# A change to a kernel

A Trainium2 kernel in raw Bass. Each change is traced through the code before it is run; then its result is given, and at the end why.

## The inputs

From the reference program:

~~~python
D_MODEL = 1024
BATCH = 1
SEQ = 512
DEPTH = 1
GRID_W = 64
N_MEM = 256
HEAD_DIM = 64
NA_HEADS = 6
NA_WIDTH = NA_HEADS * HEAD_DIM
NA_WIN_ROWS = 8
NA_WIN_COLS = 16
RW_HEADS = 6
RW_WIDTH = RW_HEADS * HEAD_DIM
DECAY_LORA = 64
AAA_LORA = 64
GATE_LORA = 128
MEM_HEADS = 4
MEM_WIDTH = MEM_HEADS * HEAD_DIM
N_BRANCH = 3
N_EXPERTS = 16
EC_CAPACITY = 2
EXPERT_FF = 2 * D_MODEL
RMS_EPS = 1e-6
GN_EPS = 64e-5
IN_WIDTHS = (NA_WIDTH, NA_WIDTH, NA_WIDTH, RW_WIDTH, RW_WIDTH, RW_WIDTH, DECAY_LORA, AAA_LORA, GATE_LORA, MEM_WIDTH, D_MODEL, D_MODEL, D_MODEL)
D_IN = sum(IN_WIDTHS)
CHUNK = 64
MIX_A_WIDTH = D_MODEL // 2
MIX_B_WIDTH = D_MODEL - MIX_A_WIDTH
A_GROUPS = 8
A_GROUP_DIM = MIX_A_WIDTH // A_GROUPS
A_BLOCK = 128
B_HEADS = 8
B_HEAD_DIM = MIX_B_WIDTH // B_HEADS
B_LEFT_CHUNKS = 8
B_BAND = (B_LEFT_CHUNKS + 1) * CHUNK
REL_CLIP = 128
PEER_HEADS = 8
PEER_NKEYS = 128
PEER_EXPERTS = PEER_NKEYS * PEER_NKEYS
PEER_QDIM = 256
PEER_HALF = PEER_QDIM // 2
EPS = 1e-6
def setup_inputs(seed=0):
    out = dict(first_inputs(seed))
    for name, value in second_inputs(seed + 1).items():
        if name != "x":
            out[name + "_2"] = value
    return out
def setup_inputs(seed=0):
    import zlib
    import numpy as np
    out = dict(_drawn_inputs(seed))
    spreads = {}
    factors = {'norm_mix_g': 3.11,
     'norm_mem_g': 8.0,
     'na_rpb': 5.493,
     'rw_mu_w': 7.635,
     'rw_w2': 2.843,
     'rw_a0': 3.193,
     'rw_k_k': 27.675,
     'rw_k_a': 4.714,
     'rw_ln_g': 23.326,
     'rw_ln_b': 18.137,
     'norm_ffn_g': 3.375,
     'ln_mix_g_2': 3.97,
     'gmlp_norm_g_2': 20.282,
     'q_norm_g_2': 8.0,
     'k_norm_g_2': 8.0,
     'rel_bias_2': 24.149,
     'ln_ffn_g_2': 64.0,
     'gmlp_b_s_2': 3.545}
    for name, (base, spread) in spreads.items():
        noise = np.random.default_rng([zlib.crc32(name.encode()), seed]).standard_normal(out[name].shape)
        drawn = base * np.exp(spread * noise) if base else spread * noise
        out[name] = jnp.asarray(drawn.astype(out[name].dtype))
    for name, factor in factors.items():
        out[name] = (out[name] * factor).astype(out[name].dtype)
    return out
~~~

## The kernel

This version passes the check below. Parts that the changes do not touch are left out, as marked.

~~~python
import itertools
import math
# ... lines 3 to 9 stand in the diff
    0, 128, 256, 512, 896, 960, 992, 1280, 1792, 1920, 2432, 2560, 2688, 2696)
(K_MIX, K_MEM, K_FFN, K_MIX2, K_FFN2, K_MU, K_MUWA, K_W0, K_A0, K_KK, K_KA, K_RK, K_LNG, K_LNB, K_QN, K_KN, K_END) = (
    0, 8, 16, 24, 32, 40, 58, 60, 66, 72, 75, 78, 81, 84, 87, 88, 89)
BASE = 16512
# ... lines 14 to 19 stand in the diff
class Counts:
    def __init__(self):
        self.point, self.total, self.strict = {}, {}, False
    def set(self, name, sem, n):
        if not self.strict:
            assert self.point.get(name, (sem,))[0] is sem, name
            self.point[name] = (sem, n)
class Engine:
    def __init__(self, e, counts, sem):
        self.e, self.c, self.sems, self.seen = e, counts, sem, {}
        self.sem, self.n, self.link = None, 0, None
    def signals(self, name):
        self.sem, self.n = self.sems[name], 0
    def wait_ge(self, *names):
        for name in names:
            if name in self.c.point:
                self.at_least(*self.c.point[name])
            else:
                assert not self.c.strict, name
    def at_least(self, sem, n):
        if self.seen.get(id(sem), 0) < n:
            self.e.wait_ge(sem, n)
            self.seen[id(sem)] = n
    def own(self):
        if self.n:
            self.at_least(self.sem, self.n if self.link is None else self.link)
    def done(self, inst, name=None):
        inst.then_inc(self.sem, 1)
        self.n += 1
        if name is not None:
            self.mark(name)
    def mark(self, name):
        self.c.set(name, self.sem, self.n)
    def dma(self, out, in_, sem, name):
        s = self.sems[sem]
# ... lines 55 to 64 stand in the diff
        i = self.e.matmul(out, l, r, start=st, stop=sp, skip_group_check=True)
        if name is not None:
            self.done(i, name)
    def tr(self, out, in_, ident, name=None):
        i = self.e.transpose(out, in_, ident[0:in_.shape[0], 0:in_.shape[0]])
        if name is not None:
            self.done(i, name)
# ... lines 72 to 77 left out
class Lanes(Engine):
    def tt(self, o, a, b, op, name=None, free=False):
        free or self.own()
        self.done(self.e.tensor_tensor(o, a, b, op), name)
    def ts(self, o, a, s1, op, s2=None, op2=None, name=None, free=False):
        free or self.own()
        if op2 is None:
            self.done(self.e.tensor_scalar(o, a, s1, None, op), name)
        else:
            self.done(self.e.tensor_scalar(o, a, s1, s2, op, op2), name)
    def stt(self, o, a, sc, b, o0, o1, name=None, free=False):
        free or self.own()
        self.done(self.e.scalar_tensor_tensor(out=o, in0=a, scalar=sc, in1=b, op0=o0, op1=o1), name)
    def cp(self, o, a, name=None, free=False):
        free or self.own()
        self.done(self.e.tensor_copy(o, a), name)
# ... lines 94 to 102 left out
    def ttr(self, o, a, b, scale, start, o0, o1, acc, name=None, free=False):
        free or self.own()
        self.done(self.e.tensor_tensor_reduce(out=o, in0=a, in1=b, scale=scale, scalar=start, op0=o0, op1=o1, accum_out=acc), name)
# ... lines 106 to 118 left out
    def act(self, o, a, f, name=None, **k):
        self.own()
        self.done(self.e.activation(o, a, f, **k), name)
# ... lines 122 to 124 left out
    def next(self, tag="", skip=0):
        self.n += skip
        n, k = self.n, len(self.ids)
        self.n += 1
        before = [(self.name, n - k)] if n >= k else list(self.first)
        return self.ids[n % k], (self.name, n), before
def bc(ap, n):
    return ap.to_broadcast(list(ap.shape[:-1]) + [n])
def pair(ap):
    return ap.rearrange("p (a b) -> p a b", a=2)
# ... lines 135 to 141 stand in the diff
        names = "abcd"[:len(shape)]
        return a.rearrange("p (" + " ".join(names) + ") -> p " + " ".join(names), **dict(zip(names, shape)))
    def A(name, off, *shape, dt=F32):
        assert D0 + off + int(np.prod(shape)) <= O_TAIL, (name, off, shape)
        return T(name, D0 + off, *shape, dt=dt)
    def L(name, off, *shape, dt=F32):
        return T(name, O_TAIL + off, *shape, dt=dt)
# ... lines 149 to 154 stand in the diff
    small = T("small", O_SMALL, 192)
    ring = [T(f"ring{i}", O_RING + 2048 * (NS - 1 - i), 2048) for i in range(NS)]
    X = T("x", O_X, 4, 1024)
    def col(k, n=1):
        return cols[:, k:k + n]
    def row3(ap, n):
        return ap.rearrange("p (a b) -> p a b", a=1).to_broadcast([128, n, ap.shape[-1]])
# ... lines 162 to 211 left out
        dv.tt(lo, w, hi.bitcast(F32), SUB, name=("wlo", n))
# ... lines 213 to 215 left out
    def pe_start(pe):
        pe.signals("pe_in")
        for i2 in range(2):
            for c in range(8):
                pe.wait_ge("ident", ("xn_a", 2 * i2), ("xn_a", 2 * i2 + 1))
# ... lines 221 to 294 left out
    def po_start(po):
        po.signals("pool_rw")
        po.fill(small[:, 8:9], 1.0, name="one_a")
        po.wait_ge(("hlo", 7), ("tr_h", 7))
# ... lines 299 to 312 left out
        turn = Turn("fill", FB, [("evict_in", 10)])
# ... lines 314 to 329 left out
        for _ in range(MEM_LAG):
# ... lines 331 to 337 left out
        for half in range(2):
# ... lines 339 to 367 left out
        for _ in range(MEM_LAG - 2):
            yield
        turn = Turn("fill", FB)
        turn.n = 38
# ... lines 372 to 378 left out
    def ac_filler(ac):
        turn = Turn("fill", FB)
        free = [None, None]
        for m in range(35):
# ... lines 383 to 390 left out
            if free[q] is not None:
                ac.wait_ge(free[q])
# ... lines 393 to 396 left out
            if 6 <= m < 9:
# ... lines 398 to 403 left out
                if free[q] is not None:
                    ac.wait_ge(free[q])
# ... lines 406 to 415 left out
        ac.act(sc, sc, ACT.Sqrt, name="mem_std")
        for _ in range(MEM_LAG - 1):
# ... lines 418 to 425 left out
        for half in range(2):
# ... lines 427 to 463 left out
        before = iter(())
# ... lines 465 to 473 left out
        for _ in before:
# ... lines 475 to 488 left out
        b, use, before = turn.next()
# ... lines 490 to 506 left out
    def ac_prep(ac, turn, d):
        ac.signals(f"act_rw{d}")
        gone = 0
        def upto(n):
            nonlocal gone
            step, gone = n - gone, n
# ... lines 513 to 534 left out
        b, use, _ = turn.next()
# ... lines 536 to 541 left out
        ac.act(T5, T5, ACT.Exp, scale=-DECAY, name=("e0", d))
        ac.act(T3, T4, ACT.Exp, scale=DECAY, name=("e1", d))
        ac.act(T4, T4, ACT.Exp, scale=-DECAY, name=("e2", d))
# ... lines 545 to 547 left out
    def dv_prep(dv, turn, d):
# ... lines 549 to 552 left out
        def upto(n):
            nonlocal gone
            step, gone = n + 2 * d - gone, n + 2 * d
# ... lines 556 to 573 left out
        turn.next(skip=5)
# ... lines 575 to 578 left out
        dv.tt(T5, T4, T3, SUB, name=("e0_in", d))
# ... lines 580 to 586 left out
        dv.tt(K, K, P1, MUL, name=("k_new", d))
# ... lines 588 to 594 left out
        dv.tt(T2, T2, T1, MUL, name=("b_vec", d))
# ... lines 596 to 619 left out
    def po_prep(po, d):
        if d == 0:
            po.wait_ge(("evict_in", 10), ("proj", 10))
        else:
            po.wait_ge(("y_ps", 0, 7), ("state", 0, 7))
        po.fill(SS[0], 0.0, name=("zero_state", d))
# ... lines 626 to 638 left out
    def pe_matrix(pe, turn, d, j):
# ... lines 640 to 656 left out
        for n, src in enumerate((None, T2, K, VV)):
# ... lines 658 to 682 left out
        for n in range(1, 6):
# ... lines 684 to 691 left out
            for g in range(2):
                b, use, before = turn.next()
                pe.wait_ge(("x", d, j, n, g), ("tt", d, j, n - 1, g), *before)
                for i in range(3):
                    for q in range(2):
                        x, tt = X1[HALF[1 - q], 3 * g + i, :], TT[HALF[1 - q], 3 * g + i, :]
                        last = (i, q) == (2, 1)
# ... lines 699 to 702 left out
        b, use, before = turn.next()
# ... lines 704 to 721 left out
        b, use, before = turn.next()
# ... lines 723 to 758 left out
        b, use, _ = turn.next()
# ... lines 760 to 771 left out
        b, use, _ = turn.next()
# ... lines 773 to 789 left out
        for _ in range(4):
# ... lines 791 to 795 left out
        level(dv, BT[1], slice(0, 6), 1, M4, name=("masked", d, j, 1))
# ... lines 797 to 825 left out
    def pe_chunks(pe, turn, d, j):
        M4, ATok, At, U0 = bufs(j)
        for q in range(2):
# ... lines 829 to 832 left out
            for e in range(2):
                b, use, before = turn.next()
                pe.wait_ge(("at", d, j, q), ("state", d, n - 1) if n else ("zero_state", d), *before)
# ... lines 836 to 909 left out
        for _ in range(6):
# ... lines 911 to 937 left out
        turn = Turn("pb", PB, [("evict_in", 10), ("hlo", 7)])
# ... lines 939 to 944 left out
        turn = Turn("pb", PB)
# ... lines 946 to 951 left out
        turn = Turn("pb", PB)
# ... lines 953 to 960 left out
    def halve(dv, src, hi, lo, name=None):
        dv.cp(hi, src)
        dv.tt(lo, src, hi.bitcast(F32), SUB, name=name)
# ... lines 964 to 1019 left out
        ps, use, before = out_bank(("var",))
# ... lines 1021 to 1058 left out
        ps, use, _ = out_bank(("var",))
# ... lines 1060 to 1080 left out
        ac.act(N5, lg, ACT.Sigmoid, name="sig_g")
# ... lines 1082 to 1089 left out
        st, tt = mid_turns()
# ... lines 1091 to 1125 left out
        st, tt = mid_turns()
# ... lines 1127 to 1159 left out
        st, tt = mid_turns()
# ... lines 1161 to 1205 left out
    def ac_btile(ac, m, tile, taken, n0=0):
# ... lines 1207 to 1240 left out
        turn = Turn("out", list(range(8)), MID_END)
# ... lines 1242 to 1251 left out
        turn = Turn("wo", list(range(7)), [("out", 23)])
# ... lines 1253 to 1291 left out
        turn = Turn("out", list(range(8)))
# ... lines 1293 to 1315 left out
        turn = Turn("wo", list(range(7)))
# ... lines 1317 to 1337 left out
    def ac_norm(ac, i, junk, sq, col0=0, of=None):
# ... lines 1339 to 1342 left out
        ac.act(q, q, ACT.Sqrt, name=(sq, "std", i))
# ... lines 1344 to 1397 left out
        return next(n for n in range(192) if n not in EXTRA and turn_of(n) == r)
# ... lines 1399 to 1416 left out
    def po_moe(po):
        po.signals("pool_moe")
        for i in range(4):
            po.wait_ge(("xn1", i))
            po.dma(h_dram.rearrange("(a p) f -> p a f", p=128)[:, i, :], XN1[:, i, :], f"h_stored{i // 2}", ("h_stored", i))
        for c in range(8):
            if c == 0:
                po.wait_ge("route_end", ("h_stored", 1), ("h_stored", 3))
            if c == 1:
                po.wait_ge(("moe", 3))
            if c >= 2:
                po.wait_ge(("x_ps", c - 2))
# ... lines 1429 to 1434 left out
        for _ in range(5):
# ... lines 1436 to 1440 left out
        for _ in range(3):
# ... lines 1442 to 1519 left out
        for n, src in enumerate((top, idxf)):
# ... lines 1521 to 1533 left out
        dv.cp(ii8, ti8, name="route_end")
# ... lines 1535 to 1570 left out
    def ac_moe(ac):
        ac.signals("act_moe")
        ac.wait_ge("logits")
        ac.act(lgt, lgt, ACT.Exp, name="exp_r")
        xt = Turn("moe_x", XBK)
        xt.next()
        b, use, _ = xt.next()
# ... lines 1578 to 1581 left out
        for c in range(8):
# ... lines 1583 to 1598 left out
            for n in range(2):
                ac.wait_ge(("down_ps", c))
                if c >= 2:
                    ac.wait_ge(("put_ps", c - 2, 3, 1))
# ... lines 1603 to 1609 stand in the diff
    gate_sq, gate_sp = M("gate_sq", 14336, 512), [M(f"gate_sp{i}", 14848 + 512 * i, 512) for i in range(2)]
    QT = [M("query0", 4096, 16, 256), M("query1", 23600, 16, 256)]
    sk = M("sub_keys", 8192, 16, 128)
    k2_, v2 = M("k_2", 10240, 4, 512), M("v_2", 12288, 4, 512)
    gT, aT = M("g_t", 14336, 8, 256), M("a_t", 16384, 8, 256)
    uv, fT = M("gate_uv", 18432, 2, 2, 512), M("f_t", 18432, 8, 256)
    ws = M("w_s", 20480, 8, 128)
    cand, rowb = M("cand", 21504, 256), M("row_gain", 21760, 1024)
# ... lines 1618 to 1626 left out
    TILES = 22
    Q0, K0, V0, GV0, GU0, O0, P0 = 0, 2, 4, 6, 8, 10, 14
# ... lines 1629 to 1636 left out
    def sp_tile2(sp, s):
        if s < NS:
            sp.wait_ge(("moe", (186, 186, 191)[s]))
        elif s < 13:
            sp.wait_ge(("w2lo", s - NS))
        elif s < 15:
            sp.wait_ge(("used", 8))
        elif s < 17:
            sp.wait_ge(("used", 27 - s))
        else:
            sp.wait_ge(("used", s - 2))
        sem = f"early{s - 13}" if s in (13, 14) else f"ring{(s + 1) % NS if s < 13 else s % 2}"
        sp.dma(place2(s), I["wt2"][SEQ[s] if s < 10 else s % TILES], sem, ("tile2", s))
# ... lines 1650 to 1652 left out
    def sp_first(sp):
# ... lines 1654 to 1679 left out
        sp.dma(sk, I["skT"].rearrange("p (a b) -> p a b", a=16), "sub_keys", "sub_keys")
        sp_tile2(sp, 15)
# ... lines 1682 to 1687 stand in the diff
        for m in range(6):
            sp_tile2(sp, TILES + m)
        sp.wait_ge(("xg", 3))
        sp.dma(rowb, I["rows"][:, 1024:2048], "row_gain", ("ffn_g", 1))
        sp_bias(sp, 0)
        sp_bias(sp, 1)
        for m in range(6, 9):
            sp_tile2(sp, TILES + m)
        for h in range(2, 8):
            sp_bias(sp, h)
            if h < 5:
# ... lines 1699 to 1704 stand in the diff
        yield from ((("q", j), 2 + j) for j in range(2))
        yield ("out", 5), 6
        yield from ((("k", j), 4 + j) for j in range(2))
        for t in range(8):
            yield from ((("s", t, e), 2 * (t % 2) + e) for e in range(2))
        yield from ((("t", t), 4 + t % 2) for t in range(8))
        yield from ((key, b) for key, b in ((("out", 6), 7), (("out", 7), 6), (("out", 8), 7), (("o", 0), 6), (("out", 9), 6), (("o", 1), 7),
# ... lines 1712 to 1726 left out
    def pe_first(pe, few):
# ... lines 1728 to 1760 left out
        def rows_of_query(i):
            b, use, before = few.next()
            w = w8(place2(P0))
            pe.wait_ge(("tile2", P0), ("f_t", i, 0), ("f_t", i, 1), *before)
# ... lines 1765 to 1856 left out
        b, use, before = few.next()
        w = w8(place2(P0 + 1))
        pe.wait_ge(("tile2", P0 + 1), ("f_t", 1, 0), ("f_t", 1, 1), *before)
# ... lines 1860 to 1866 left out
    def ac_first(ac, few):
        ac.signals("act_mix2")
        sc = st8[:, 8:10]
        def out(s):
# ... lines 1871 to 1874 left out
            ac.wait_ge(("used", s), "n_inv")
# ... lines 1876 to 1879 left out
        def high(s):
            ac.wait_ge(("tile2", s), ("used", s - 2))
# ... lines 1882 to 1895 left out
        ac.act(W2S[1][0], w8(place2(1)), ACT.Copy, name=("w2hi", 1))
# ... lines 1897 to 1941 left out
        ac.act(sc, sc, ACT.Sqrt, name=("gv_std", 0))
# ... lines 1943 to 1951 left out
        ac.act(q, q, ACT.Sqrt, name=("x3", "std", 0))
# ... lines 1953 to 1959 left out
        def rows_of_query(i):
            b, use, _ = few.next()
            ac.wait_ge(("used", P0) if i else ("qrow_ps", 0))
# ... lines 1963 to 1971 left out
        def scores(h):
            b, use, _ = few.next()
            ac.wait_ge(("score_ps", 0, h))
# ... lines 1975 to 1981 left out
        for half in (1, 0):
# ... lines 1983 to 1987 left out
        ac.act(q, q, ACT.Sqrt, scale=1.0 / 1024, bias=EPS_C, name=("x3", "std", 1))
        ac.wait_ge(("x3", "inv", 1))
# ... lines 1990 to 1993 left out
        b, use, _ = few.next()
        ac.wait_ge(("used", P0 + 1))
# ... lines 1996 to 2000 left out
    def dv_first(dv, few):
# ... lines 2002 to 2021 left out
        def head_norm(x):
# ... lines 2023 to 2027 left out
            dv.ts(hs, hs, 1.0 / 64, MUL, 1e-6, ADD, name=("qk_var", 0, x))
        def head_scale(x):
            dv.wait_ge(("qk_std", 0, x))
            dv.recip(hs, hs)
            for j in range(2):
                wj = qk[:, j, x, :].rearrange("p (a b) -> p a b", b=64)
# ... lines 2034 to 2039 stand in the diff
        moe_add(1)
        gained(1)
# ... lines 2042 to 2111 left out
        for half in range(2):
# ... lines 2113 to 2119 left out
        for half in range(2):
# ... lines 2121 to 2127 left out
        dv.ts(q, q, 1.0 / 1024, MUL, 1e-6, ADD, name=("x3", "var", 0))
        dv.wait_ge(("x3", "std", 0))
        dv.recip(q, q)
        dv.ts(XN[0], X[:, 0, :], q, MUL, name=("xn3", 0))
        ps, use, _ = FIRST["f", 0, 1]
        dv.wait_ge(("f_ps0", 0, 1))
        for x in range(4):
            c = 4 + x
# ... lines 2136 to 2142 stand in the diff
                dv.wait_ge(("x3", "std", 1))
                dv.recip(q, q, name=("x3", "inv", 1))
        dv.wait_ge(("ffn_g", 0))
        dv.tt(XN[0], XN[0], rowb, MUL, name=("xn3g", 0))
        for _ in head:
            pass
        dv.wait_ge(("f_ps0", 1, 1))
        dv.tt(XN[1], XN[1], rowb, MUL, name=("xn3g", 1))
        few.next(skip=6)
    UNITS = [(h, j) for h in range(8) for j in range(2)]
    def pe_pass(pe, p, turn, wide):
# ... lines 2154 to 2158 left out
        def project(m):
            b, use, before = wide.next()
            pe.wait_ge(("tile2", TILES * p + m), ("g", p, 5), ("g", p, 7), *before)
# ... lines 2162 to 2165 left out
        for _ in range(4):
# ... lines 2167 to 2227 left out
        for m in range(O0, P0):
            b, use, before = turn.next()
            w = w8(place2(TILES * p + m))
            for j in range(2):
                pe.wait_ge(("tile2", TILES * p + m), ("aT", p, 7), ("aG", p, 1), *before)
# ... lines 2233 to 2247 left out
    def ac_pass(ac, p, turn, wide):
# ... lines 2249 to 2251 left out
        def out(m, dst, f, done, between=()):
            b, use, _ = wide.next()
            yield
            for f_ in between:
# ... lines 2256 to 2262 stand in the diff
        a, b_ = 2 * p, 2 * p + 1
        ac.wait_ge(("t_ps2", 0, 7))
        for j, i in enumerate((a, b_)):
            ac.wait_ge(("x_block", i))
            ac.act(JK, X[:, i, :], ACT.Square, scale=1.0 / 32, accum_out=small[:, 186 + j:187 + j])
        yield
        for j, i in enumerate((a, b_)):
# ... lines 2270 to 2276 left out
        def features(name, src, dst, kcol):
            for c2 in range(4):
                b, use, _ = turn.next()
                if c2 % 2 == 0:
                    ac.wait_ge((src, p, c2))
# ... lines 2282 to 2297 left out
        for j in range(2):
            b, use, _ = turn.next()
            ac.wait_ge(("qk_ps", p, 1, j))
            ac.act(k2_[:, :, 128 * (2 * p + j):128 * (2 * p + j) + 128], PS[b].rearrange("p (a b) -> p a b", a=4), ACT.Copy,
                   scale=col(K_KN), name=use)
# ... lines 2303 to 2356 left out
        ac.act(q, q, ACT.Sqrt, name=("x3_both", "std", p))
# ... lines 2358 to 2362 left out
    def dv_pass(dv, p, turn, wide):
# ... lines 2364 to 2382 left out
        def features(name, src, dst, kcol):
            for c2 in range(4):
                b, use, _ = turn.next()
                if c2 % 2:
                    dv.wait_ge((src, p, c2))
# ... lines 2388 to 2392 left out
        def head_norm(x):
# ... lines 2394 to 2396 left out
            dv.wait_ge(("used", O0))
# ... lines 2398 to 2474 left out
        for m in range(O0, P0):
# ... lines 2476 to 2478 left out
            dv.wait_ge(("used", TILES * p + m))
# ... lines 2480 to 2496 left out
        for i in (a, b_):
            dv.tt(XN[i], XN[i], rowb, MUL, name=("xn3g", i))
    st_, siu, sif = M("top_s", 22784, 2, 16), M("top_i", 22816, 2, 16, dt=U32), M("top_if", 22848, 2, 16)
    posu, pai = M("pos", 22880, 16, dt=U32), M("pos_2", 22896, 2, 16, dt=U32)
    pf, e12, oh = M("pos_f", 22928, 2, 16), M("pick_i", 22960, 2, 16), M("onehot", 22992, 2, 16, 16)
    eidx = [M(f"eidx{i}", 28208 + 128 * i, 128, dt=I32) for i in range(2)]
    soft, dots = M("soft", 28464, 2, 128), M("dots", 28720, 2, 128)
    sc4, best = M("score", 28976, 2, 2, 128), M("best", 29488, 8, 16)
# ... lines 2505 to 2518 stand in the diff
        for n in range(512):
            s = min((held[s] is not None, held[s] if held[s] is not None else s, s) for s, (_, first, _) in enumerate(ROW_BUFFERS) if n >= first)[2]
            slots.append((s, ROW_BUFFERS[s][2] if held[s] is None else ("sum", held[s])))
# ... lines 2522 to 2529 stand in the diff
        n = 0
        while n < 512:
            group = row_group(n)
# ... lines 2533 to 2539 stand in the diff
                if done % 18 == 1 and owed:
                    yield owed.pop(0)
                g, step = done // STEPS, done % STEPS
                if step == 20 and g < 31:
                    yield ("s", (g + 1) // 8, (g + 1) % 8)
                if step == 24 and g < 31:
                    yield ("t", (g + 1) // 8, (g + 1) % 8)
                yield ("c", g // 8, g % 8, step)
                done += 1
            for m in group:
                yield ("u", m)
            yield ("w", group)
            if group[-1] == LAST - 1 or group[-1] % 128 == 127 and group[-1] < LAST:
                yield ("out", group[-1] // 128)
            if 127 < n < LAST and n % 128 == ADD_LAG:
                yield ("add", n // 128 - 1)
            if n == LAST + ADD_LAG:
                yield ("add", 3)
            if n - 3 in pass_rows:
                yield ("n",)
            if n in pass_rows:
                yield ("m",)
            if 0 <= n - 190 < 48 and (n - 190) % 6 == 0:
# ... lines 2563 to 2572 stand in the diff
            sp.wait_ge(("last_end", half))
            sp.dma(O.rearrange("(a p) f -> p a f", p=128)[:, 3, q], X[:, 3, q], "out", ("stored", 3 + half))
    def second_turns():
        left = [last_of[b] for b in (0, 1, 2, 3, 6, 7)]
        return Turn("b2b", [0, 1, 2], left), Turn("b2w", [3], left), left
    def pe_peer(pe):
        few = few_turn()
        pe_first(pe, few)
        pe.signals("pe_peer")
        turn, wide, left = second_turns()
        second = pe_pass(pe, 1, turn, wide)
        for ev in peer_order():
            if ev[0] == "m":
                next(second, None)
            elif ev[0] == "p":
# ... lines 2588 to 2591 left out
                pe.wait_ge(("tile2", s), *([("f", p, 5), ("f", p, 7)] if p else [("f_t", 1, 1)]), *before)
# ... lines 2593 to 2603 left out
            elif ev[0] == "w":
                for n in ev[1]:
                    i, k = n // 128, n % 128
                    rows_ = buf_of(n)
                    if n >= LAST:
# ... lines 2609 to 2612 left out
                        for half in range(2):
                            for r in range(2):
                                q = slice(64 * r, 64 * r + 64)
                                pe.mm(PS[ends[half][0]][q, :], diag[n % 4][q, q], rows_[q, 1024 + 512 * half:1536 + 512 * half],
                                      n == LAST, n == 511, ("sum", n) if half and r else ("sum_half", n) if r else None)
                        continue
                    pe.wait_ge(("diag", n))
                    if k == 0:
                        pe.wait_ge(*left if i == 0 else [("rows_end", i - 1)])
                    for half in range(2):
                        for r in range(2):
                            to = r if half == 0 else 1 - r
# ... lines 2625 to 2630 stand in the diff
                for r in range(2):
                    to = 1 - r
                    pe.mm(PS[VB[1]][64 * to:64 * to + 64, :], ident[64 * r:64 * r + 64, 64 * r:64 * r + 64],
                          XN[min(i, 2)][64 * r:64 * r + 64, 512:1024], name=("total", i) if r else None)
    def buf_of(n):
        return ROW_BUFFERS[ROW_SLOTS[n][0]][0]
# ... lines 2637 to 2640 left out
    def ac_peer(ac):
        few = few_turn()
        ac_first(ac, few)
        ac.signals("act_peer")
        turn, wide, _ = second_turns()
        second, banks = ac_pass(ac, 1, turn, wide), {}
        for ev in peer_order():
# ... lines 2648 to 2651 left out
            elif ev[0] == "q":
                p, m = ev[1:]
                b, use, _ = banks[("p", p, m)]
                ac.wait_ge(("used", TILES * p + P0 + m))
                ac.act(QT[p][:, 2 * m:2 * m + 2, :], pair(PS[b]), ACT.Copy, name=use)
                ac.mark(("query", p, m))
            elif ev[0] == "t":
                i, h = ev[1:]
                b, use, _ = banks[("s", i, h)]
                ac.wait_ge(("score_ps", i, h))
# ... lines 2662 to 2669 left out
            elif ev[0] == "u":
                n = ev[1]
                group = row_group(n if n < GROW or n >= LAST else n - n % 2)
                if n == group[-1]:
                    i, k = group[0] // 128, group[0] % 128
                    d = dots[:, i % 2, k:k + len(group)]
                    ac.wait_ge(("dot", n))
                    ac.act(d, d, ACT.Gelu_apprx_tanh, name=("gelu", n))
            elif ev[0] == "w":
                for n in ev[1]:
# ... lines 2680 to 2689 stand in the diff
                if i == 3:
                    ac.wait_ge(("total", 2))
                ac.act(XN[min(i, 2)][:, 512:1024], PS[VB[1]], ACT.Copy, name=("crossed", i))
    def dv_choose(dv, i, h):
# ... lines 2694 to 2712 left out
        if i:
            dv.wait_ge(("soft", i - 1, h))
# ... lines 2715 to 2735 left out
        dv.tt(oh, oh, sif.rearrange("p a (c b) -> p a c b", c=1).to_broadcast([128, 2, 16, 16]), MUL)
        yield
        dv.reduce(e12, oh, ADD)
        yield
        dv.stt(eidx[i % 2][:, 16 * h:16 * h + 16], e12[:, 0, :], 128.0, e12[:, 1, :], MUL, ADD, name=("eidx", i, h))
        yield
        dv.wait_ge(("soft", i, h))
# ... lines 2743 to 2749 stand in the diff
        dv_first(dv, few)
        dv.signals("dve_peer")
        turn, wide, _ = second_turns()
        second = dv_pass(dv, 1, turn, wide)
        head, step = None, dv.n
        for ev in peer_order():
            if ev[0] == "n":
                next(second, None)
            elif ev[0] == "c":
# ... lines 2759 to 2761 left out
                dv.link = step
                next(head)
                step = dv.n
                dv.link = None
            elif ev[0] == "u":
                n = ev[1]
# ... lines 2768 to 2781 stand in the diff
            x = X[:, 3, 512 * half:512 * half + 512]
            dv.wait_ge(("sum", 511) if half else ("sum_half", 511))
            dv.tt(x, x, PS[b[half]], ADD, name=("last_end", half))
    def po_peer(po):
        for n in range(512):
            i, k = n // 128, n % 128
            s, freed = ROW_SLOTS[n]
# ... lines 2789 to 2795 stand in the diff
        pe_mid(pe)
        pe_merge(pe)
# ... lines 2798 to 2813 left out
    def po_program(po):
        po_start(po)
        po_rw(po)
        po_moe(po)
        po_peer(po)
    def sp_program(sp):
        sp_start(sp)
        sp_rw(sp)
        sp_mid(sp)
        sp_merge(sp)
# ... lines 2824 to 2829 stand in the diff
    class Semaphores(dict):
        def __missing__(self, name):
# ... lines 2832 to 2834 left out
    for program, kind in ((pe_program, Tensor), (dv_program, Lanes), (ac_program, Scalar), (po_program, Lanes), (sp_program, Engine)):
        program(kind(Still(), counts, sems))
# ... lines 2837 to 2853 left out
def constants():
# ... lines 2855 to 2875 left out
    e = np.arange(16)
    for r in (0, 32):
        c[r:r + 16, C_EM:C_EM + 128] = (e[:, None] % 2) == (p[None, :] // 64)
        c[r:r + 16, C_ES:C_ES + 8] = (e[:, None] // 2) == np.arange(8)[None, :]
    return c
def tiles(w):
    k, n = w.shape
# ... lines 2883 to 2888 stand in the diff
    ch = [w[:, 128 * c:128 * c + 128] for c in range(46)]
    order = list(range(9, 20)) + list(range(0, 9)) + [20, 21]
    gates = []
    br = np.concatenate([f["w_branch_na"][0], f["w_branch_rw"][0], f["w_branch_mem"][0]], 0)
    order += [22 + 8 * b + 2 * f2 + a for f2 in range(4) for b in range(3) for a in range(2)]
    parts = [tiles(np.concatenate([ch[c] for c in order], 1)), tiles(f["w_mem_kv"][0]), tiles(br)]
# ... lines 2895 to 2922 left out
    idx = np.where(ok, np.clip(p - x, -128, 128) + 128, 257)
    abias = np.stack([np.concatenate([f["rel_bias_2"][0, h], low])[idx] for h in range(8)], 1)
    return {
        "x": f["x"][0], "mem": f["mem"][0], "wt": wt, "wt2": np.concatenate(wt2, 0), "cols": cols, "consts": constants(),
        "w2a2": np.concatenate([f["rw_w2"][0].transpose(1, 0, 2).reshape(64, 768), f["rw_a2"][0].transpose(1, 0, 2).reshape(64, 768)], 0),
        "g2": f["rw_g2"][0], "nab": nab.reshape(128, 6144), "abias": abias.reshape(128, 4096),
        "rt": f["w_router"][0].reshape(8, 128, 16).transpose(1, 0, 2).reshape(128, 128),
        "eg": expert_in(f["w_exp_gate"][0]), "eu": expert_in(f["w_exp_up"][0]),
        "ed": f["w_exp_down"][0].reshape(8, 2, 8, 2, 128, 1024).transpose(0, 2, 4, 1, 3, 5).reshape(8, 8, 128, 4096),
        "rows": np.concatenate([np.broadcast_to(v[None, :], (128, v.shape[0])) for v in
# ... lines 2933 to 2939 stand in the diff
    from concourse.bass_utils import run_bass_kernel_spmd
    nc = bacc.Bacc("TRN2", target_bir_lowering=False, num_devices=1)
    arrays = {k: np.ascontiguousarray(v) for k, v in layouts(inputs).items()}
    I = {k: nc.dram_tensor("in_" + k, v.shape, mybir.dt.from_np(v.dtype), kind="ExternalInput").ap() for k, v in arrays.items()}
    O = nc.dram_tensor("out_0", (512, 1024), mybir.dt.float32, kind="ExternalOutput").ap()
    block_program(nc, I, O)
    r = run_bass_kernel_spmd(nc, [{"in_" + k: v for k, v in arrays.items()}], core_ids=[0])
    return r.results[0]["out_0"].reshape(1, 512, 1024)
~~~

## The check

Each version is built for the chip and then run in the instruction-level simulator with its race detector on. The run must end, and the outputs must be finite and agree with the reference within bounds. A version can fail by a data race, a semaphore race, a deadlock, NaN or inf, wrong values, a read of memory that it has not written, or a refusal by the build. The simulator fills memory that was never written with NaN and refuses most reads of bytes that still belong to an earlier tile.

## Change 1, to the kernel above

~~~diff
--- before.py
+++ after.py
@@ -3,7 +3,7 @@
 import numpy as np
 import concourse.bass as bass
 from concourse import mybir
-F32, F32R, I32, U32 = mybir.dt.float32, mybir.dt.float32r, mybir.dt.int32, mybir.dt.uint32
+F32, F32R, I32, U32, BF16 = mybir.dt.float32, mybir.dt.float32r, mybir.dt.int32, mybir.dt.uint32, mybir.dt.bfloat16
 ACT, ALU, AX = mybir.ActivationFunctionType, mybir.AluOpType, mybir.AxisListType
 ADD, SUB, MUL, MAX = ALU.add, ALU.subtract, ALU.mult, ALU.max
 C_IDENT, C_ONES, C_M4, C_LVL, C_EYE, C_HEADS, C_SPREAD, C_SCAN, C_BD, C_IOTA, C_WM, C_EM, C_ES, C_END = (
@@ -14,6 +14,7 @@
 O_COLS, O_SMALL, O_X, O_RING, D0, O_TAIL = 2696, 2792, 2984, 7080, 13224, 36824
 WORDS = 53208
 NS = 3
+DN, KEYS = 24, 128
 class Still:
     def __getattr__(self, name):
         return lambda *a, **k: self
@@ -55,10 +56,14 @@
         self.c.total[sem] = self.c.total.get(sem, 0) + 16
         self.e.dma_start(out, in_).then_inc(s, 16)
         self.c.set(name, s, self.c.total[sem])
-    def gather(self, out, table, idx, sem, name):
+    def gather(self, out, table, idx, sem, name, last=None):
         s = self.sems[sem]
         self.c.total[sem] = self.c.total.get(sem, 0) + 16
-        self.e.indirect_dma_start(out, None, table, bass.IndirectOffsetOnAxis(ap=idx, axis=0)).then_inc(s, 16)
+        at = bass.IndirectOffsetOnAxis(ap=idx, axis=0)
+        if last is None:
+            self.e.indirect_dma_start(out, None, table, at).then_inc(s, 16)
+        else:
+            self.e.indirect_dma_start(out, None, table, at, bounds_check=last, oob_is_err=False).then_inc(s, 16)
         self.c.set(name, s, self.c.total[sem])
 class Tensor(Engine):
     def mm(self, out, l, r, st=True, sp=True, name=None):
@@ -135,7 +140,7 @@
 def block_program(nc, I, O):
     def T(name, off, *shape, dt=F32):
         n = int(np.prod(shape))
-        assert off + n <= WORDS, (name, off, shape)
+        assert off + n // (2 if dt == BF16 else 1) <= WORDS, (name, off, shape)
         a = nc.alloc_sbuf_tensor_at(name, [128, n], dt, offset=BASE + 4 * off, align_bytes=4)[:, :]
         if len(shape) == 1:
             return a
@@ -149,6 +154,7 @@
     PS = [nc.alloc_psum_tensor(f"ps{i}", [128, 512], F32)[:, :] for i in range(8)]
     p_dram = nc.dram_tensor("p_scratch", (128, 35 * 512), F32, kind="Internal").ap()
     h_dram = nc.dram_tensor("h_scratch", (512, 1024), F32, kind="Internal").ap()
+    xt_dram = nc.dram_tensor("xt_scratch", (128, 2048), F32, kind="Internal").ap()
     cons = T("cons", 0, C_END)
     ident, ones = cons[:, 0:128], cons[:, C_ONES:C_ONES + 128]
     cols = T("cols", O_COLS, K_END)
@@ -1603,7 +1609,7 @@
                 ac.act(YE[c % 2][:, 512 * n:512 * n + 512], PS[DBK[n]], ACT.Copy, name=("ye", c))
             xt.next(skip=7)
     def M(name, off, *shape, dt=F32):
-        assert off + int(np.prod(shape)) <= WORDS - D0, (name, off, shape)
+        assert off + int(np.prod(shape)) // (2 if dt == BF16 else 1) <= WORDS - D0, (name, off, shape)
         return T(name, D0 + off, *shape, dt=dt)
     XN = [M(f"xn{i}", o, 1024) for i, o in enumerate((0, 1024, 14336, 15360))]
     TN = [M(f"xn_mix{i}", 16384 + 1024 * i, 1024) for i in range(2)]
@@ -1682,6 +1688,8 @@
         sp_tile2(sp, 16)
         sp.wait_ge(("xn3g", 1))
         sp.dma(rowb, I["rows"][:, 0:1024], "row_gain", ("final_g", 1))
+        sp.wait_ge(("f_t", 0, 0), ("f_t", 0, 1), ("f_t", 1, 0), ("f_t", 1, 1))
+        sp.dma(xt_dram.rearrange("p (a b) -> p a b", a=8), fT, "feature_rows", "xt_saved")
         for s in range(17, 22):
             sp_tile2(sp, s)
     def sp_second(sp):
@@ -1699,6 +1707,12 @@
                 sp_tile2(sp, TILES + 7 + h)
         for m in range(12, 22):
             sp_tile2(sp, TILES + m)
+        sp.wait_ge("xt_saved", ("used", TILES + P0 - 1))
+        sp.dma(XT0, xt_dram.rearrange("p (a b) -> p a b", a=8), "feature_rows", "xt0")
+    def sp_dense(sp):
+        for d in range(DN):
+            sp.wait_ge(("dense_ps", d - 2) if d >= 2 else ("used", 2 * TILES - 2 + d))
+            sp.dma(DT[d % 2], I["peer_dense"][d], f"dense{d % 2}", ("dense", d))
     def first_uses():
         yield from ((("g", c2), 4 + c2) for c2 in range(4))
         yield from ((("out", s), s % 2) for s in range(5))
@@ -2034,6 +2048,7 @@
                 dv.tt(wj, wj, bc(hs[:, 8 * j:8 * j + 8].rearrange("p (a b) -> p a b", b=1), 64), MUL, name=("qk_n", 0, x))
         dv.ts(QS_C, col(K_QN), 0.125, MUL, name="q_scale")
         dv.fill(EPS_C, 1e-6, name="eps")
+        dv.cp(keys_b, cons[:, C_IOTA:C_IOTA + KEYS])
         low(0)
         moe_add(0)
         gained(0)
@@ -2136,7 +2151,7 @@
             dv.ts(fT[:, c, 0:128], ps[:, 128 * x:128 * x + 128], col(K_FFN2 + c), MUL, name=use)
         dv.mark(("f_t", 0, 1))
         head = dv_choose(dv, 0, 0)
-        for step in range(STEPS - 2):
+        for step in range(STEPS - 3):
             next(head)
             if step == 13:
                 q = st8[:, 1:2]
@@ -2256,7 +2271,7 @@
                 f_()
             ac.wait_ge(("used", TILES * p + m))
             if m == GV0:
-                ac.wait_ge(("used", P0 + 7))
+                ac.wait_ge(("used", P0 + 7), "xt_saved")
             ac.act(dst, pair(PS[b]), f, name=use)
             ac.mark(done)
             yield
@@ -2505,14 +2520,25 @@
     diag = [T(f"diag{i}", o, 128) for i, o in enumerate((1792, 1936, 2064, 2192))]
     low, tot, inv = (small[:, 64 + 32 * n:96 + 32 * n] for n in range(3))
     io16 = cons[:, C_IOTA:C_IOTA + 16].rearrange("p (a b) -> p a b", a=1)
-    EARLY = [M(f"gb{i}", 29744 + 2048 * i, 2048) for i in range(5)] + [M("gb5", 2048, 2048)]
-    MIDDLE = [M(f"gb{6 + i}", o, 2048) for i, o in enumerate((10240, 12288, 16384))]
+    keys_b, junk = T("keys_b", 128, KEYS, dt=BF16), [M(f"junk{i}", 2048 + 1024 * i, 1024) for i in range(2)]
+    near = [T("near0", 2560, 128), M("near1", 29616, 128)]
+    XT0 = M("xt_0", 16384, 8, 256)
+    DT = [ring[0], ring[1]]
+    G0 = [M("gate_e0", 10240, 128, DN), M("gate_e1", 4096, 128, DN)]
+    eq_b = [M(f"eq_b{i}", 13312 + 4 * DN * i, DN, 8, dt=BF16) for i in range(2)]
+    gk_b = [M(f"gk_b{i}", 13312 + 8 * DN + 12 * DN * i, 3, DN, 8, dt=BF16) for i in range(2)]
+    jk_b = [M(f"jk_b{i}", 20480 + 512 * i, KEYS, 8, dt=BF16) for i in range(2)]
+    keys_j, keys_i = M("keys_j", 27696, KEYS, 8, dt=BF16), T("keys_i", 2320, DN, 8, dt=BF16)
+    ij_b = [T(f"ij_b{i}", 256 + 320 * i, 2, 128, dt=BF16) for i in range(2)]
+    g_b = [T(f"g_b{i}", 384 + 320 * i, 3, 128, dt=BF16) for i in range(2)]
+    pick_u, pick_f, g_rest = M("pick_u", 21760, 2, 128, dt=U32), M("pick_f", 22016, 2, 128), M("g_rest", 22272, 128)
+    AD = [T(f"dense_a{i}", 1280 + 256 * i, 256) for i in range(2)]
+    EARLY = [M(f"gb{i}", 29744 + 2048 * i, 2048) for i in range(5)]
     THIRD = T("gb9", O_RING, 2048)
-    LATE = [T(f"gb{10 + i}", O_RING + 2048 * (NS - 1 - i), 2048) for i in range(2)] + [M("gb12", 18432, 2048)]
-    STEPS, GROW, ADD_LAG, LAST = 27, 244, 2, 504
+    LATE = [M("gb12", 18432, 2048)]
+    STEPS, GROW, ADD_LAG, LAST = 28, 244, 2, 504
     VB = [6, 7]
     ROW_BUFFERS = [(t, 0, None) for t in EARLY[2:]] + [(THIRD, 0, ("used", 10)), (EARLY[0], 0, ("used", 13)), (EARLY[1], 0, ("used", 14))]
-    ROW_BUFFERS += [(t, 172, ("used", TILES + P0 - 1)) for t in MIDDLE]
     ROW_BUFFERS += [(t, GROW, ("used", 2 * TILES - 1)) for t in LATE]
     def row_slots():
         held, slots = [None] * len(ROW_BUFFERS), []
@@ -2522,8 +2548,33 @@
             held[s] = n
         return slots
     ROW_SLOTS = row_slots()
+    def near_only(n):
+        freed = ROW_SLOTS[n][1]
+        return n < 256 and freed is not None and freed[0] == "sum"
     def row_group(n):
         return (n,) if n < GROW or n >= LAST else (n, n + 1)
+    def dense_steps():
+        at = {}
+        def put(row, *ev):
+            at.setdefault(row if row < GROW else row - row % 2, []).append(ev)
+        for i, row in enumerate((196, 227)):
+            put(row, "la", i)
+            put(row + 1, "lt", i)
+            put(row + 3, "lb", i)
+        for m in range(32):
+            row = 201 + 2 * m + (4 if m > 15 else 0)
+            put(row, "gj", m)
+            put(row + 2, "gm", m)
+            if m % 2:
+                put(row + 4, "ge", m // 2)
+        for d in range(DN):
+            row = 274 + 8 * d
+            put(row, "dh", d)
+            put(row + 2, "da", d)
+            put(row + 4, "dp", d)
+        put(274 + 8 * DN + 2, "de")
+        return at
+    DENSE = dense_steps()
     def peer_order():
         done, p, owed = STEPS, 2, []
         pass_rows = [24 + 31 * k // 10 for k in range(-1, 52)]
@@ -2533,7 +2584,7 @@
             ahead = 16 + min(8, n) + max(0, min(8, (n - 8) // 4))
             need = min(32 * STEPS, STEPS * (ahead + group[-1]) // 16) if n > 2 else STEPS
             while done < need:
-                if done >= STEPS + 2 and done % 18 == 11 and p < 8:
+                if done >= STEPS + 1 and done % 18 == 11 and p < 8:
                     yield ("p", 0, p)
                     owed.append(("q", 0, p))
                     p += 1
@@ -2563,10 +2614,11 @@
                 yield ("p", 1, (n - 190) // 6)
             if 0 <= n - 194 < 48 and (n - 194) % 6 == 0:
                 yield ("q", 1, (n - 194) // 6)
+            yield from DENSE.get(n, ())
             n = group[-1] + 1
     def sp_peer(sp):
         for i in range(3):
-            sp.wait_ge(("rows_end", i))
+            sp.wait_ge(("rows_end", i), *([("dense_end", i)] if i < 2 else []))
             sp.dma(O.rearrange("(a p) f -> p a f", p=128)[:, i, :], X[:, i, :], "out", ("stored", i))
         for half in range(2):
             q = slice(512 * half, 512 * half + 512)
@@ -2625,6 +2677,34 @@
                             pe.mm(PS[VB[half]][64 * to:64 * to + 64, :], diag[n % 4][64 * r:64 * r + 64, 64 * r:64 * r + 64],
                                   rows_[64 * r:64 * r + 64, 1024 + 512 * half:1536 + 512 * half], k == 0, k == 127 or n == LAST - 1,
                                   ("sum", n) if half and r else None)
+            elif ev[0] == "lt":
+                i = ev[1]
+                b, use, before = turn.next()
+                pe.wait_ge(("pick_f", i), *before)
+                for x, src in enumerate((pick_f[:, 0, :], pick_f[:, 1, :], soft[:, i, :])):
+                    pe.tr(PS[b][:, 128 * x:128 * x + 128], src, ident, ("turned_ps", i) if x == 2 else None)
+            elif ev[0] == "gm":
+                m = ev[1]
+                if m % 2 == 0:
+                    gate_bank = turn.next()
+                pe.wait_ge(("keyed", m), *gate_bank[2])
+                for t in range(8):
+                    o = PS[gate_bank[0]][:, DN * (8 * (m % 2) + t):DN * (8 * (m % 2) + t) + DN]
+                    for x in range(3):
+                        pe.mm(o, jk_b[m % 2][:, :, t], gk_b[m % 2][:, x, :, t], x == 0, x == 2, ("spread_ps", m) if x == 2 and t == 7 else None)
+            elif ev[0] == "dh":
+                d = ev[1]
+                b, use, before = few.next()
+                pe.wait_ge(("dense", d), "xt0", *before)
+                for k in range(8):
+                    pe.mm(PS[b][:, 0:256], DT[d % 2][:, 128 * k:128 * k + 128], XT0[:, k, :], k == 0, k == 7, ("dense_h", d) if k == 7 else None)
+            elif ev[0] == "dp":
+                d = ev[1]
+                pe.wait_ge(("dense_a", d), ("gate_e", 15), ("gate_e", 14), ("listed", 1))
+                for i in range(2):
+                    for half in range(2):
+                        pe.mm(PS[2 * i + half], AD[d % 2][:, 128 * i:128 * i + 128], DT[d % 2][:, 1024 + 512 * half:1536 + 512 * half],
+                              d == 0, d == DN - 1, ("dense_ps", d) if i and half else None)
             elif ev[0] == "out":
                 i = ev[1]
                 pe.wait_ge(("crossed", i))
@@ -2680,10 +2760,31 @@
                     i, k = n // 128, n % 128
                     d = dots[:, i % 2, k:k + 1]
                     ac.wait_ge(("inv", i, k // 16))
-                    ac.act(d, d, ACT.Copy, scale=soft[:, i % 2, k:k + 1], name=("weight", n))
+                    ac.act(d, d, ACT.Copy, scale=(near[i][:, k:k + 1] if i < 2 else soft[:, i % 2, k:k + 1]), name=("weight", n))
                     if n >= 4:
                         ac.wait_ge(("sum", n - 4))
                     ac.act(diag[n % 4], ident, ACT.Copy, scale=d, name=("diag", n))
+            elif ev[0] == "lt":
+                turn.next()
+            elif ev[0] == "gm":
+                if ev[1] % 2 == 0:
+                    gate_bank = turn.next()
+            elif ev[0] == "ge":
+                m = ev[1]
+                b, use, _ = gate_bank
+                ac.wait_ge(("spread_ps", 2 * m + 1))
+                if m >= 8:
+                    ac.wait_ge(("score_ps", 1, 7))
+                ac.act(G0[m // 8][:, 16 * (m % 8):16 * (m % 8) + 16, :], PS[b][:, 0:16 * DN].rearrange("p (a b) -> p a b", a=16), ACT.Copy, name=use)
+                ac.mark(("gate_e", m))
+            elif ev[0] == "dh":
+                d = ev[1]
+                b, use, _ = few.next()
+                ac.wait_ge(("dense_h", d))
+                if d >= 2:
+                    ac.wait_ge(("dense_ps", d - 2))
+                ac.act(AD[d % 2], PS[b][:, 0:256], ACT.Gelu_apprx_tanh, name=use)
+                ac.mark(("dense_g", d))
             elif ev[0] == "out":
                 i = ev[1]
                 ac.wait_ge(("sum", min(128 * i + 127, LAST - 1)), ("dot", 128 * min(i, 2) + 127))
@@ -2743,7 +2844,13 @@
         dv.recip(inv[:, g:g + 1], tot[:, g:g + 1])
         yield
         e = soft[:, i % 2, 16 * h:16 * h + 16]
-        dv.ts(e, e, inv[:, g:g + 1], MUL, name=("inv", i, h))
+        if i >= 2:
+            dv.ts(e, e, inv[:, g:g + 1], MUL, name=("inv", i, h))
+            yield
+        else:
+            dv.ts(e, e, inv[:, g:g + 1], MUL)
+            yield
+            dv.stt(near[i][:, 16 * h:16 * h + 16], e12[:, 0, :], float(KEYS - DN), e, ALU.is_lt, MUL, name=("inv", i, h))
         yield
     def dv_peer(dv):
         few = few_turn()
@@ -2768,14 +2875,68 @@
                 i, k = n // 128, n % 128
                 u = buf_of(n)[:, 0:1024]
                 dv.wait_ge(("row", n), ("xn3g", i))
-                dv.ttr(u, u, XN[i], 1.0, 0.0, MUL, ADD, dots[:, i % 2, k:k + 1], name=("dot", n), free=True)
+                if i < 2:
+                    if n >= 2:
+                        dv.wait_ge(("dot", n - 2))
+                    dv.ttr(junk[n % 2], u, XN[i], 1.0, 0.0, MUL, ADD, dots[:, i % 2, k:k + 1], name=("dot", n), free=True)
+                else:
+                    dv.ttr(u, u, XN[i], 1.0, 0.0, MUL, ADD, dots[:, i % 2, k:k + 1], name=("dot", n), free=True)
+            elif ev[0] == "la":
+                i = ev[1]
+                eu = eidx[i].bitcast(U32)
+                dv.ts(pick_u[:, 0, :], eu, 7, ALU.logical_shift_right)
+                dv.ts(pick_u[:, 1, :], eu, KEYS - 1, ALU.bitwise_and)
+                if i:
+                    dv.wait_ge(("turned_ps", 0))
+                dv.cp(pick_f, pick_u, name=("pick_f", i))
+                if i == 0:
+                    dv.cp(keys_j, keys_b.rearrange("p (a b) -> p a b", b=1).to_broadcast([128, KEYS, 8]))
+                    dv.cp(keys_i, keys_b[:, KEYS - DN:KEYS].rearrange("p (a b) -> p a b", b=1).to_broadcast([128, DN, 8]))
+            elif ev[0] == "lt":
+                list_bank = turn.next()
+            elif ev[0] == "lb":
+                i = ev[1]
+                b, use, _ = list_bank
+                dv.wait_ge(("turned_ps", i))
+                g_ = PS[b][:, 256:384]
+                dv.cp(ij_b[i], pair(PS[b][:, 0:256]))
+                dv.cp(g_b[i][:, 0, :], g_)
+                dv.tt(g_rest, g_, g_b[i][:, 0, :], SUB, name=use)
+                dv.cp(g_b[i][:, 1, :], g_rest)
+                dv.tt(g_rest, g_rest, g_b[i][:, 1, :], SUB)
+                dv.cp(g_b[i][:, 2, :], g_rest, name=("listed", i))
+            elif ev[0] == "gj":
+                m = ev[1]
+                i, q = m // 16, slice(8 * (m % 16), 8 * (m % 16) + 8)
+                eq, gk = eq_b[m % 2], gk_b[m % 2]
+                if m >= 2:
+                    dv.wait_ge(("spread_ps", m - 2))
+                dv.tt(eq, keys_i, ij_b[i][:, 0:1, q].to_broadcast([128, DN, 8]), ALU.is_equal)
+                dv.tt(jk_b[m % 2], keys_j, ij_b[i][:, 1:2, q].to_broadcast([128, KEYS, 8]), ALU.is_equal)
+                dv.tt(gk, eq.rearrange("p (x a) b -> p x a b", x=1).to_broadcast([128, 3, DN, 8]),
+                      g_b[i][:, :, q].rearrange("p x (a b) -> p x a b", a=1).to_broadcast([128, 3, DN, 8]), MUL, name=("keyed", m))
+            elif ev[0] == "gm":
+                if ev[1] % 2 == 0:
+                    turn.next()
+            elif ev[0] == "da":
+                d = ev[1]
+                dv.wait_ge(("dense_g", d), ("gate_e", 15))
+                for i in range(2):
+                    a = AD[d % 2][:, 128 * i:128 * i + 128]
+                    dv.tt(a, a, G0[i][:, :, d], MUL, name=("dense_a", d))
+            elif ev[0] == "de":
+                dv.wait_ge(("dense_ps", DN - 1))
+                for i in range(2):
+                    for half in range(2):
+                        x = X[:, i, 512 * half:512 * half + 512]
+                        dv.tt(x, x, PS[2 * i + half], ADD, name=("dense_end", i))
             elif ev[0] == "add":
                 i = ev[1]
                 dv.wait_ge(("total", i))
                 for half in range(2):
                     x = X[:, i, 512 * half:512 * half + 512]
                     dv.tt(x, x, PS[VB[half]], ADD, name=("rows_end", i), free=True)
-        few.n += sum(ev[0] in ("p", "s") for ev in peer_order())
+        few.n += sum(ev[0] in ("p", "s", "dh") for ev in peer_order())
         b = [few.next()[0] for _ in range(2)]
         dv.link = None
         for half in range(2):
@@ -2789,7 +2950,7 @@
             po.wait_ge(("eidx", i, k // 16))
             if freed is not None:
                 po.wait_ge(freed)
-            po.gather(buf_of(n), I["peer_uv"], eidx[i % 2][:, k:k + 1], f"gb{s}", ("row", n))
+            po.gather(buf_of(n), I["peer_uv"], eidx[i % 2][:, k:k + 1], f"gb{s}", ("row", n), KEYS * (KEYS - DN) - 1 if near_only(n) else None)
     def pe_program(pe):
         pe_start(pe)
         pe_rw(pe)
@@ -2824,6 +2985,7 @@
         sp_moe(sp)
         sp_first(sp)
         sp_second(sp)
+        sp_dense(sp)
         sp_peer(sp)
         for name, n in sorted(sp.c.total.items()):
             sp.at_least(sp.sems[name], n)
@@ -2883,6 +3045,10 @@
     return w.reshape(k // 128, 128, n // 256, 256).transpose(2, 1, 0, 3).reshape(n // 256, 128, (k // 128) * 256)
 def expert_in(w):
     return w.reshape(8, 2, 4, 2, 128, 2, 1024).transpose(0, 5, 2, 4, 1, 3, 6).reshape(8, 2, 4, 128, 4096)
+def dense_rows(u, v):
+    n = DN * KEYS
+    ut = u[-n:].reshape(DN, KEYS, 8, 128).transpose(0, 3, 2, 1).reshape(DN, 128, 1024)
+    return np.concatenate([ut, v[-n:].reshape(DN, KEYS, 1024)], 2)
 def layouts(a):
     f = {k: np.asarray(v) for k, v in a.items()}
     w = f["w_in"][0]
@@ -2933,7 +3099,7 @@
                                 (f["norm_final_g"], f["ln_ffn_g_2"][0], f["gmlp_norm_g_2"][0])], 1),
         "wsT": f["gmlp_w_s_2"][0].transpose(2, 0, 1).reshape(128, 1024), "bsT": f["gmlp_b_s_2"][0].T,
         "skT": f["peer_sub_keys_2"][0].reshape(16, 128, 128).transpose(2, 0, 1).reshape(128, 2048),
-        "peer_uv": np.concatenate([f["peer_u_2"][0], f["peer_v_2"][0]], 1),
+        "peer_uv": np.concatenate([f["peer_u_2"][0], f["peer_v_2"][0]], 1), "peer_dense": dense_rows(f["peer_u_2"][0], f["peer_v_2"][0]),
     }
 def kernel(**inputs):
     import concourse.bacc as bacc
~~~

### Trace

1. The diff, in order.
- `BF16`, `DN, KEYS = 24, 128`.
- `gather` gains a bounds limit. `T` and `M` count bf16 at half a word. `xt_dram` is added.
- `sp_first` saves `fT`, and `sp_second` reloads it into `XT0`. `sp_dense` streams 24 tiles into `DT` = ring0/ring1.
- `keys_b` is written in `dv_first`, which makes 25 head steps as before, since `STEPS` is now 28.
- AC waits on `xt_saved` at GV0.
- The row buffers drop from 13 to 7, and new buffers are laid out. `DENSE` events are added for PE, AC and DVE.
- `dv_choose` gains a step that writes `near`. Dots of rows below 256 go to `junk`.
- The Pool gather is limited for near-only rows. `peer_dense` is added.

2. Space in `M` words.
- junk 2048..4096, G0[1] 4096..7168 (old QT[0]), G0[0] 10240..13312.
- eq_b ends at 13504, since 24*8/2 = 96 words each. gk_b takes 288 each and ends at 14080, below XN[2] at 14336.
- XT0 16384..18432, gb12 18432..20480, jk_b 20480..21504.
- pick_u, pick_f and g_rest run 21760..22400 inside `rowb`.
- keys_j 27696..28208 lies between QT[1] and eidx. near1 29616..29744 lies between best and gb0.
- gb4 ends at 29744+10240 = 39984 = 53208-13224.

No live pair among the printed buffers overlaps by address alone; the reuses need order.

3. Space in `cons`. keys_b is 128..192 (ones), ij_b/g_b 256..896, AD 1280..1792, diag0 1792..1920, diag3 ends at 2320, keys_i 2320..2416, near0 2560..2688. `dv.cp(keys_b, cons[:, C_IOTA:...])` reads 1920..2048. Is that before diag1 at 1936 is written? The first diag follows a weight, which waits on `("inv", ...)`, a later DVE result, so yes. Whether `ones` is read after the start of `dv_first` lies in lines left out.

4. Skipped gathers. `near_only(n)` needs n < 256 and a release of kind "sum", so every buffer's first gather is full and no NaN remains. Limit: 128*104-1 = 13311. A skipped index has first key at least 104, and `near` multiplies by `e12[:,0,:] < 104`, so its weight is 0 times a finite gelu. Could a stale row grow by in-place products? `dv.ttr(junk[n % 2], u, ...)` leaves u intact for i < 2, and from 256 every gather is full.

5. junk order. Dot n waits on dot n-2, and the first write follows row 0 and thus eidx(0,0). The old gb5 held these words with the same release. Closed.

6. Generator count. The normalisation now has two steps for every i, so a head has 28 yields. `dv.link` is the count after the previous head step, which covers the scaling that `near` reads. With done starting at 28, `done >= STEPS + 1` still fires p=2 at 29 and its q at 37; s(0,2) comes at 28+20 = 48. q(0,3) at 55 precedes s(0,3) at 76, and q(0,7) at 127 precedes s(0,7) at 188.

7. Are eidx and soft complete when listed? The 16th head ends at done 448, and 28*(32+n)/16 >= 448 gives n = 224, before `la` 1 at 227. `la` 0 is at 196. eidx[0] is rewritten in head 16 near n = 236, later on DVE. soft[0] is turned at row 197. Head 16's score is issued by PE after it (done 440, n about 220), and its score bank is read only after `score_ps`. The exact exp lines are left out.

8. The turn banks. The last pass-1 user is `features`, where AC and DVE both call `turn.next()` for each c2, so the counters meet. Pass rows end at 182 (DVE 185). lt0 is at 197. gm0 is at 203 and takes a bank for a pair; lt1 at 228 takes one on PE, AC and DVE alike. At row 207 the order is ge(0), gm(2), gj(3), so AC still holds the old `gate_bank` when it reads pair 0. lt1 waits on the release three turns back, pair 4, whose ge came earlier. No wait runs against event order. lb names `use` on the third and last PSUM read.

9. Gate contents. A pair of m fills 24*16 = 384 columns, within one 512-column bank. Each t group has three matmuls with start on the first. By the Trainium skill on PSUM, a start clears bits and not data, and earlier groups of the bank are finished, so they keep their sums. AC copies 16 tokens to `G0[m // 8]`, m = 0..15, filling 128 tokens twice. The three bf16 terms of the gate weight recover nearly fp32. Keys up to 127 are exact in bf16.

10. Reuse by the gates. DVE writes eq_b over v2 at row 201, after `turned_ps` 0, issued by PE after all pass-1 reads. G0[0] follows spread_ps. G0[1] waits on `("score_ps", 1, 7)`, issued near row 204, the last read of QT[0]. pick_u follows DVE's own last use of `rowb`. jk_b waits on spread_ps m-2.

11. XT0. `fT` is saved after all four f_t marks, before AC may refill the area at GV0 (`"xt_saved"`). Tile 17 now queues behind this save. Does f_t(1,1) need tile 17? PE uses f_t 1 with tile P0+1 = 15, and tile 17 itself waits on used 15, so no cycle. The reload waits on used 35, the last read of aT, as the old middle buffers did. The DRAM read waits for the write's full count, as the Trainium skill on DMA requires.

12. Dense tiles. d=0 waits on used 42 for ring0, d=1 on used 43 for ring1, later ones on dense_ps d-2. THIRD is ring2, separate. u tiles come as feature by key, eight chunks. The product with XT0 is key by 256 tokens. G0[i][:, :, d] matches key 104+d, and the last 24*128 table rows match it too. v is key by 1024, so the result is token rows.

13. Banks of the dense sum: 0..3, first at row 278, after gate_e 15 (row 270) and listed 1; both reader engines have left banks 0..3. VB is 6 and 7. dense_h takes `few`, advanced at the same event on PE and AC and counted by DVE with "dh". dh rows run 274..458, before LAST. With s and t about two rows apart, the release two turns back is always earlier. AD reuse waits on dense_ps d-2 in AC.

14. The end. `de` is at 468 after dense_ps 23, and DVE waits on its own earlier adds. Stores of blocks 0 and 1 wait on both rows_end and dense_end. `sp_dense` holds no one who must feed it.

15. Operand rules. The added DVE patterns have at most three free dimensions and read at most one PSUM tensor. Matmul pairs are both bf16 or both fp32. Shifts and masks run on U32. bf16 goes only to SBUF.

16. Weighing. No fault follows from the printed lines. The riskiest new access is the read of a row buffer whose gather was partly skipped, closed by `near_only` and by the `near` weight. The remaining risk is the life of `ones` and areas used in lines left out. The forecast is a pass.

Verdict before the run: it passes the check (chance of passing: 80 in 100).

### Result

The version passed the check. It also gave the right result on a Trainium2 chip.

## Why change 1 passed

A near version failed with a data race:

~~~text
RaceCondition: Single-core race (core 0)
WRITE(junk_237) without proper synchronization with prior op WRITE(junk_237) which is DVE instruction #1098, but this WRITE is only synchronized with DVE instructions through #1096.
Prior Instruction I-15833 : DVE TENSOR_TENSOR_REDUCE wait:S[gb0]>=16 out=[dt.float32@junk_237_set:[[1024, 128], [1, 1024]], dt.float32@dots_229_set:[[256, 128], [1, 1]]] in=[dt.float32@gb2_262_set:[[2048, 128], [1, 1024]], dt.float32@xn0_178_set:[[1024, 128], [1, 1024]], 0, 1] isa_opcode=174 verify=True op_name=TENSOR_TENSOR_REDUCE rd1_en=True subdim=0 shape=CustomDveShape.TTSS imm2=0.0 row=1 perf_max=0 stateful=False 
[cut]
~~~

From that version to this one:

~~~diff
--- before.py
+++ after.py
@@ -2521,5 +2521,5 @@
     low, tot, inv = (small[:, 64 + 32 * n:96 + 32 * n] for n in range(3))
     io16 = cons[:, C_IOTA:C_IOTA + 16].rearrange("p (a b) -> p a b", a=1)
-    keys_b, junk = T("keys_b", 128, KEYS, dt=BF16), M("junk", 2048, 1024)
+    keys_b, junk = T("keys_b", 128, KEYS, dt=BF16), [M(f"junk{i}", 2048 + 1024 * i, 1024) for i in range(2)]
     near = [T("near0", 2560, 128), M("near1", 29616, 128)]
     XT0 = M("xt_0", 16384, 8, 256)
@@ -2585,5 +2585,5 @@
             need = min(32 * STEPS, STEPS * (ahead + group[-1]) // 16) if n > 2 else STEPS
             while done < need:
-                if done >= STEPS + 2 and done % 18 == 11 and p < 8:
+                if done >= STEPS + 1 and done % 18 == 11 and p < 8:
                     yield ("p", 0, p)
                     owed.append(("q", 0, p))
@@ -2877,5 +2877,7 @@
                 dv.wait_ge(("row", n), ("xn3g", i))
                 if i < 2:
-                    dv.ttr(junk, u, XN[i], 1.0, 0.0, MUL, ADD, dots[:, i % 2, k:k + 1], name=("dot", n), free=True)
+                    if n >= 2:
+                        dv.wait_ge(("dot", n - 2))
+                    dv.ttr(junk[n % 2], u, XN[i], 1.0, 0.0, MUL, ADD, dots[:, i % 2, k:k + 1], name=("dot", n), free=True)
                 else:
                     dv.ttr(u, u, XN[i], 1.0, 0.0, MUL, ADD, dots[:, i % 2, k:k + 1], name=("dot", n), free=True)
~~~

The place that could most easily have broken is the discarded product of the row dots. For `i < 2` the change sends it to a scratch tile instead of in place, and the call has `free=True`, so `own()` is skipped and DVE does not wait for its own earlier instruction.

In the near version every such dot wrote the single `junk`. The message shows one `TENSOR_TENSOR_REDUCE` writing `junk_237` as DVE instruction #1098, and a later write to the same tile synchronized only through #1096. The only wait printed for the prior instruction is `S[gb0]>=16`, a gather semaphore, which does not order the later `junk` write after this one; the waits of the later write are not printed.

Here `junk[n % 2]` alternates two tiles, and `dv.wait_ge(("dot", n - 2))` waits for the last writer of the same tile. Dot n and dot n-1 may overlap, but they write different words, 2048..3072 and 3072..4096. Both lines are needed: two tiles alone would leave n and n-2 without a guaranteed wait.

The rule is the checker's, as the message states it: a second write must be synchronized with the first, also when both are DVE instructions. The old code wrote `u` in place, in the row's own buffer; reuse of that buffer passed through a gather released by a `sum`, which protected it.

The `STEPS + 1` edit does not touch `junk`: it moves the ("p", 0, 2) event from done = 47 to done = 29, and the later ("p", 0, p) events 18 steps earlier with it.

The trace in hindsight. The forecast was right, and step 5 names the wait that decides it, but it leaves out why that wait is enough. It speaks of "Dot n waits on dot n-2" and then of the first write and the old gb5's release; it never says that `free=True` drops the own-engine wait, nor that the parity of `junk[n % 2]` makes n-2 the only conflicting writer. Step 16 then ranked the partly skipped gather as riskiest, while the near fault lay in the junk writes.

Steps 2 and 6 and the 25 head steps of step 1 recount correctly, p=2 at 29 (step 6) included. Steps 3, 7 and 16 rested on left-out lines for `ones` and the exp. The pass settles those doubts for the simulator, and the chip run gave the right result.

To carry over. When in-place results of unwaited DVE instructions are redirected to shared scratch, check for each scratch tile that the next writer waits for the previous one, counting the rotation against the distance of the wait.
